# A change to a kernel

A Trainium2 kernel in Tile for eight cores. Each change is traced through the code before it is run; then its result is given, and at the end why.

## The inputs

From the reference program:

~~~python
D_MODEL = 1024
BATCH = 1
SEQ = 512
DEPTH = 1
CHUNK = 64
D_MIX = D_MODEL
D_LRU = D_MIX // 2
D_SGU = D_MIX - D_LRU
LRU_HEADS = 8
LRU_HEAD_DIM = D_LRU // LRU_HEADS
CONV_WIDTH = 4
LRU_C = 8.0
SGU_HEADS = 8
SGU_HEAD_DIM = D_SGU // SGU_HEADS
SGU_BLOCK = 128
N_GROUPS = 4
EXPERTS_PER_GROUP = 8
N_EXPERTS = N_GROUPS * EXPERTS_PER_GROUP
TOP_K = 2
D_EXPERT = D_MODEL // 2
MOE_BLOCK = 512
EPS = 1e-6
kernel_name = "hybrid_rglru_gmlp_hmoe_block"
_drawn_inputs = setup_float32
def setup_float32(seed: int = 0) -> dict:
    key = jax.random.key(0)
    ks = jax.random.split(key, 32)
    f32 = jnp.float32
    L = DEPTH
    nrm = lambda k, shape, scale: jax.random.normal(k, shape, f32) * scale
    gain = lambda k, shape: 1.0 + 0.01 * jax.random.normal(k, shape, f32)
    base = jax.random.uniform(ks[10], (L, D_LRU), f32, 0.9, 0.999) ** (1.0 / LRU_C)
    lru_lambda = jnp.log(base) - jnp.log1p(-base)
    return {
        "x": nrm(ks[0], (BATCH, SEQ, D_MODEL), 1.0),
        "c": nrm(ks[1], (BATCH, D_MODEL), 1.0),
        "ada_w": nrm(ks[2], (L, D_MODEL, 6 * D_MODEL), D_MODEL ** -0.5),
        "ada_b": nrm(ks[3], (L, 6 * D_MODEL), 0.01),
        "norm1_g": gain(ks[4], (L, D_MODEL)),
        "w_in": nrm(ks[5], (L, D_MODEL, 2 * D_MIX), D_MODEL ** -0.5),
        "conv_w": nrm(ks[6], (L, CONV_WIDTH, D_LRU), CONV_WIDTH ** -0.5),
        "conv_b": nrm(ks[7], (L, D_LRU), 0.01),
        "gate_a_w": nrm(ks[8], (L, LRU_HEADS, LRU_HEAD_DIM, LRU_HEAD_DIM), LRU_HEAD_DIM ** -0.5),
        "gate_a_b": nrm(ks[9], (L, D_LRU), 0.01),
        "gate_i_w": nrm(ks[11], (L, LRU_HEADS, LRU_HEAD_DIM, LRU_HEAD_DIM), LRU_HEAD_DIM ** -0.5),
        "gate_i_b": nrm(ks[12], (L, D_LRU), 0.01),
        "lru_lambda": lru_lambda,
        "sgu_ln_g": gain(ks[13], (L, D_SGU)),
        "sgu_ln_b": nrm(ks[14], (L, D_SGU), 0.01),
        "sgu_w": nrm(ks[15], (L, SGU_HEADS, SGU_BLOCK, SGU_BLOCK), SGU_BLOCK ** -0.5),
        "sgu_b": gain(ks[16], (L, SGU_HEADS, SGU_BLOCK)),
        "w_out": nrm(ks[17], (L, D_MIX, D_MODEL), D_MIX ** -0.5),
        "norm2_g": gain(ks[18], (L, D_MODEL)),
        "router_group_w": nrm(ks[19], (L, D_MODEL, N_GROUPS), D_MODEL ** -0.5),
        "router_group_b": nrm(ks[20], (L, N_GROUPS), 0.01),
        "router_expert_w": nrm(ks[21], (L, D_MODEL, N_EXPERTS), D_MODEL ** -0.5),
        "router_expert_b": nrm(ks[22], (L, N_EXPERTS), 0.01),
        "expert_w1": nrm(ks[23], (L, N_EXPERTS, D_MODEL, D_EXPERT), D_MODEL ** -0.5),
        "expert_w3": nrm(ks[24], (L, N_EXPERTS, D_MODEL, D_EXPERT), D_MODEL ** -0.5),
        "expert_w2": nrm(ks[25], (L, N_EXPERTS, D_EXPERT, D_MODEL), D_EXPERT ** -0.5),
        "final_g": gain(ks[26], (D_MODEL,)),
    }
def setup_float32(seed=0):
    import zlib
    import numpy as np
    out = dict(_drawn_inputs(seed))
    spreads = {}
    factors = {'norm1_g': 12.86,
     'conv_b': 28.624,
     'gate_a_b': 64.0,
     'gate_i_b': 195.792,
     'sgu_ln_g': 200.0,
     'sgu_ln_b': 200.0,
     'sgu_b': 64.0,
     'norm2_g': 35.219,
     'router_group_b': 29.417,
     'router_expert_b': 118.173,
     'final_g': 164.374}
    for name, (base, spread) in spreads.items():
        noise = np.random.default_rng([zlib.crc32(name.encode()), seed]).standard_normal(out[name].shape)
        drawn = base * np.exp(spread * noise) if base else spread * noise
        out[name] = __import__('jax').numpy.asarray(drawn.astype(out[name].dtype))
    for name, factor in factors.items():
        out[name] = (out[name] * factor).astype(out[name].dtype)
    return out
def setup_inputs():
    return {k: jnp.asarray(v).astype(jnp.bfloat16) for k, v in setup_float32(0).items()}
~~~

## The kernel

This version passes the check below. Parts that the changes do not touch are left out, as marked.

~~~python
import math
import concourse.bass as bass
from concourse import mybir
BF = mybir.dt.bfloat16
F32 = mybir.dt.float32
ACT = mybir.ActivationFunctionType
OP = mybir.AluOpType
AX = mybir.AxisListType
ENG = mybir.EngineType
EPS = 1e-6
CAP = 72
OFF = 128 - CAP
OV = 2 * CAP - 128
def input_shard_spec():
    ax = ("core_a", "core_b", "hbm")
    return {
        "expert_w1": (None, ax, None, None),
        "expert_w3": (None, ax, None, None),
        "expert_w2": (None, ax, None, None),
        "ada_w": (None, ax, None),
        "c": (None, ax),
        "gate_a_w": (None, ax, None, None),
        "gate_i_w": (None, ax, None, None),
        "sgu_w": (None, ax, None, None),
        "sgu_b": (None, ax, None),
        "conv_w": (None, None, ax),
        "conv_b": (None, ax),
        "gate_a_b": (None, ax),
        "gate_i_b": (None, ax),
        "lru_lambda": (None, ax),
        "sgu_ln_g": (None, ax),
        "sgu_ln_b": (None, ax),
    }
def kernel(tc, ins, outs):
    nc = tc.nc
    ins = {k: v[tuple(slice(None) for _ in v.shape)] for k, v in ins.items()}
    V, S, G, T = nc.vector, nc.scalar, nc.gpsimd, nc.tensor
    with tc.sbuf_pool(name="sb", bufs=1) as pool, tc.psum_pool(name="ps", bufs=8) as pp:
        def sb(name, shape, dt=F32, tag=None):
            return pool.tile(shape, dt, name=name, tag=tag or name)
        def bank(name, dt=F32):
            return pp.tile([128, 512 if dt == F32 else 1024], dt, name=name, tag="bank")
        loads = []
        def after(i, j):
            tc.add_manual_dep(i.ins, j.ins.name, mybir.DependencyInfo(mybir.DependencyClass.Sync, mybir.DependencyReason.DATA))
        def ld(out, in_, depth=None, eng=None):
            i = (eng or nc.sync).dma_start(out=out, in_=in_)
            if depth:
                if len(loads) >= depth:
                    after(i, loads[-depth])
                loads.append(i)
            return i
# ... lines 53 to 55 left out
        Yall = sb("Yall", [128, 8, 128], BF)
        h2a = [sb("h2a%d" % h, [128, 4, 512], BF) for h in range(2)]
        Wd = sb("Wd", [128, 4, 4])
        Yr = [sb("Yr%d" % h, [128, 4, 512], BF) for h in range(2)]
        outA_ = sb("outA", [128, 8, 512], BF)
        outA = [outA_[0:64], outA_[64:128]]
        with tc.collective(replica_groups=[list(range(8))],
                           shared_outs=[modA[:], modB[:], statA[:], Yall[:], h2a[0][:], h2a[1][:], Wd[:],
                                        Yr[0][:], Yr[1][:], outA_[:]],
                           sems=12) as cc, \
                tc.manual_schedule(engines={ENG.SP, ENG.PE, ENG.Activation, ENG.DVE, ENG.Pool}):
            def send(i, dst, src, rep=None, rea=None, sizes=None):
                kw = dict(repeat=rep) if rep else dict(rearrange=rea)
                if sizes:
                    kw["sizes"] = sizes
                return cc.remote_dma_broadcast_einops(dst, src, remote_sem=cc.sems[i], **kw)
            def got(i, inc, dst):
                cc.wait_inc(cc.sems[i], inc, acquire=[dst])
            ccol = sb("ccol", [128, 1], BF)
            ld(ccol[:], ins["c"].rearrange("a p -> p a"))
            ada = sb("ada", [128, 6144], BF)
            ld(ada[:, 0:2048], ins["ada_w"][0][:, 0:2048])
            pidS = nc.sync.partition_id()
            xt = sb("xt", [128, 4, 1024], BF)
            xv = ins["x"][0].rearrange("(n p) d -> p n d", p=128)
            ld(xt[:, 0:2], xv[:, 0:2])
            vecs = sb("vecs", [65, 128], BF)
            chv = sb("chv", [8, 64], BF)
# ... lines 84 to 88 left out
            def small():
                def l(out, in_):
                    ld(out, in_, eng=nc.scalar)
                l(vecs[0:48], ins["ada_b"][0].rearrange("(m p) -> m p", p=128))
                l(vecs[48:56], ins["norm1_g"][0].rearrange("(m p) -> m p", p=128))
                l(vecs[56:64], ins["norm2_g"][0].rearrange("(m p) -> m p", p=128))
                l(vecs[64:65], ins["sgu_b"][0])
            def small2():
                def l(out, in_):
                    ld(out, in_, eng=nc.gpsimd)
                l(chv[0:4], ins["conv_w"][0])
                for i, n in enumerate(("conv_b", "gate_a_b", "gate_i_b", "lru_lambda")):
                    l(chv[4 + i:5 + i], ins[n])
                l(gw[:, 0], ins["gate_a_w"][0, 0])
                l(gw[:, 1], ins["gate_i_w"][0, 0])
                l(sguw[:], ins["sgu_w"][0, 0])
                l(lngb[:, 0], ins["sgu_ln_g"].broadcast_to([128, 64]))
                l(lngb[:, 1], ins["sgu_ln_b"].broadcast_to([128, 64]))
                l(wr[:, :, 0:4], ins["router_group_w"][0].rearrange("(k p) g -> p k g", p=128))
                l(wr[:, :, 4:36], ins["router_expert_w"][0].rearrange("(k p) g -> p k g", p=128))
                l(rb[:, 0:4], ins["router_group_b"].broadcast_to([64, 4]))
                l(rb[:, 4:36], ins["router_expert_b"].broadcast_to([64, 32]))
            win = sb("win", [128, 8, 4, 64], BF)
            wv = ins["w_in"][0].rearrange("(k p) (q c) -> p k q c", p=128, q=4)
            lw = [ld(win[:, k], wv[:, k, :, bass.ds(pidS * 64, 64)]) for k in range(8)]
            ld(xt[:, 2:4], xv[:, 2:4])
            D = 4
            for i in range(4):
                ld(ada[:, 2048 + 1024 * i:3072 + 1024 * i], ins["ada_w"][0][:, 2048 + 1024 * i:3072 + 1024 * i], D)
            wout = sb("wout", [128, 8, 1024], BF)
            for rr in range(4):
                for h in range(2):
                    wo = ins["w_out"][0, 512 * h:512 * h + 512].rearrange("(r c) d -> c r d", c=64)
                    ld(wout[64 * h:64 * h + 64, 2 * rr:2 * rr + 2], wo[:, 2 * rr:2 * rr + 2], D)
            w1, w3, w2 = {}, {}, {}
            def loadw(e, tag1, tag3, gate=None):
                for dst, name, tag in ((w1, "w1", tag1), (w3, "w3", tag3)):
                    t = sb("%s_%d" % (name, e), [128, 8, 512], BF, tag=tag)
                    src = ins["expert_" + name][0, e].rearrange("(k p) f -> p k f", p=128)
                    for i in range(4):
                        ld(t[:, 2 * i:2 * i + 2], src[:, 2 * i:2 * i + 2], D)
                    dst[e] = t
            for e in range(3):
                loadw(e, "w1_%d" % e, "w3_%d" % e)
            wz = sb("wz", [128, 512], BF)
            V.memset(wz[:], 0.0)
            pw = bank("warm")
            def warm(n):
                for i in range(n):
                    T.matmul(pw[:], wz[:, 0:128], wz[:], start=True, stop=True)
            warm(8)
            S.preload_act_table_set("natural_log_exp_and_others")
            th = sb("th", [128, 1])
            S.activation(th[:], ccol[:], ACT.Exp, scale=-1.0)
            small()
            idf = sb("idf", [128, 128])
            G.memset(idf[:], 0.0)
            G.affine_select(out=idf[:], in_=idf[:], compare_op=OP.not_equal, fill=1.0, base=0,
                            pattern=[[-1, 128]], channel_multiplier=1)
            mh = sb("mh", [128, 4])
            V.memset(mh[:], -0.5)
            cst = sb("cst", [128, 2])
            V.memset(cst[:, 0:1], EPS)
            V.memset(cst[:, 1:2], 0.25)
            onesb = sb("onesb", [128, 128], BF)
            V.memset(onesb[:], 1.0)
            selw = sb("selw", [128, 112], BF)
            V.memset(selw[:], 0.0)
            psuv = bank("psuv")
            V.memset(psuv[:], 0.0)
            trib = sb("trib", [128, 128], BF)
            G.affine_select(out=trib[:], in_=onesb[:], compare_op=OP.is_gt, fill=0.0, base=0,
                            pattern=[[1, 128]], channel_multiplier=-1)
            iof = sb("iof", [128, 4, CAP], tag="P")
            iot = sb("iot", [128, 4, CAP], BF)
            iov = sb("iov", [128, 4, OV])
            for e in range(2):
                G.iota(iof[:, e::2], pattern=[[0, 2], [1 - 2 * e, CAP]], base=-256 + e * (CAP - 1), channel_multiplier=0, allow_small_or_imprecise_dtypes=True)
                G.iota(iov[:, e::2], pattern=[[0, 2], [1 - 2 * e, OV]], base=CAP - 1 if e else OFF, channel_multiplier=0, allow_small_or_imprecise_dtypes=True)
            G.tensor_copy(iot[:], iof[:])
            idb = sb("idb", [128, 128], BF)
            V.tensor_copy(idb[:], idf[:])
            sel16 = sb("sel16", [128, 16])
            V.tensor_reduce(out=sel16[:], in_=idf[:].rearrange("p (a b) -> p b a", b=16), axis=AX.X, op=OP.add)
            V.tensor_copy(selw[:, 48:64], sel16[:])
            V.tensor_scalar(th[:], th[:], 1.0, None, OP.add)
            V.reciprocal(th[:], th[:])
            cond2 = sb("cond2", [128, 2], BF)
            V.tensor_mul(cond2[:, 0:1], th[:], ccol[:])
            V.scalar_tensor_tensor(cond2[:, 1:2], th[:], ccol[:], cond2[:, 0:1], OP.mult, OP.subtract)
            psmA = bank("psmA")
            for m in range(16):
                im = T.matmul(psmA[:, 2 * m:2 * m + 2], ada[:, 128 * m:128 * m + 128], cond2[:], start=True, stop=True)
                if m == 0:
                    after(lw[2], im)
            partA = sb("partA", [128, 16])
            V.tensor_reduce(out=partA[:], in_=psmA[:, 0:32].rearrange("p (m t) -> p m t", t=2), axis=AX.X, op=OP.add)
            incA = send(0, modA[:], partA[:], rep="R p f -> S p R f")
            small2()
            warm(3)
            xT = sb("xT", [128, 8, 512], BF)
            ssq = sb("ssq", [128, 4])
            rstd = sb("rstd", [128, 4])
            junk = sb("junk", [128, 1024], BF)
            wp2 = sb("wp2", [128, 1024], BF, tag="hs")
            def turnx(nn, k, eng):
                pst = bank("pst", BF)
                for kk in range(2):
                    for n in range(2):
                        T.transpose(pst[:, 256 * kk + 128 * n:256 * kk + 128 * n + 128],
                                    xt[:, 2 * nn + n, 128 * (k + kk):128 * (k + kk) + 128], idb[:])
                eng(xT[:, k:k + 2, 256 * nn:256 * nn + 256], pst[:, 0:512].rearrange("p (a b) -> p a b", a=2))
            def ssqx(nn, n, eng):
                a = ssq[:, 2 * nn + n:2 * nn + n + 1]
                if eng is V:
                    V.scalar_tensor_tensor(wp2[:], xt[:, 2 * nn + n], 1.0, xt[:, 2 * nn + n], OP.mult, OP.mult, accum_out=a)
                else:
                    S.activation(junk[:], xt[:, 2 * nn + n], ACT.Square, accum_out=a)
            def rstdx(nn):
                r = rstd[:, 2 * nn:2 * nn + 2]
                S.activation(r, ssq[:, 2 * nn:2 * nn + 2], ACT.Ln, scale=1.0 / 1024, bias=cst[:, 0:1])
                S.activation(r, r, ACT.Exp, scale=-0.5)
            for k in range(0, 8, 2):
                turnx(0, k, V.tensor_copy if k != 2 else S.copy)
            ssqx(0, 0, S)
            ssqx(0, 1, S)
            psv = bank("psv", BF)
            T.transpose(psv[:, 0:65], vecs[:], idb[0:65, 0:65])
            cv = sb("cv", [128, 65])
            V.tensor_copy(cv[:], psv[:, 0:65])
            warm(4)
            psv2 = bank("psv2", BF)
            ch = sb("ch", [64, 8])
            winf = win[:].rearrange("p k q c -> p k (q c)")
# ... lines 223 to 226 left out
            got(0, incA, modA[:])
            V.tensor_reduce(out=mA[:], in_=modA[:].rearrange("p r f -> p f r"), axis=AX.X, op=OP.add)
            V.tensor_add(mA[:], mA[:], cv[:, 0:16])
            V.scalar_tensor_tensor(sg1[:], mA[:, 8:16], 1.0, cv[:, 48:56], OP.add, OP.mult)
            def hi(k):
                if k < 3:
                    V.tensor_scalar(wp[:, 0, k], winf[:, k], sg1[:, k:k + 1], None, OP.mult)
                else:
                    S.activation(wp[:, 0, k], winf[:, k], ACT.Copy, scale=sg1[:, k:k + 1])
            def lo(k):
                V.scalar_tensor_tensor(wp[:, 1, k], winf[:, k], sg1[:, k:k + 1], wp[:, 0, k], OP.mult, OP.subtract)
            def uvmm(k, ns):
                for n in ns:
                    for hl in range(2):
                        T.matmul(psuv[:, 128 * n:128 * n + 128], xT[:, k, 128 * n:128 * n + 128], wp[:, hl, k, 128:256],
                                 start=False, stop=(k == 7 and hl == 1), skip_group_check=True)
            psz = [bank("psz%d" % hf) for hf in range(2)]
            def zmm(k, hf):
                for hl in range(2):
                    T.matmul(psz[hf][:, 0:256], wp[:, hl, k, 0:128], xT[:, k, 256 * hf:256 * hf + 256],
                             start=(k == 0 and hl == 0), stop=(k == 7 and hl == 1))
            psR = bank("psR")
            Rb = sb("Rb", [128, 512])
            def rmm(hf):
                for n in (2 * hf, 2 * hf + 1):
                    T.matmul(psR[:, 128 * n:128 * n + 128], rstd[:, n:n + 1].broadcast_to([128, 128]), idf[:], start=True, stop=True)
            hi(0)
            hi(1)
# ... lines 255 to 261 left out
            for k in range(8):
# ... lines 263 to 269 left out
                if k == 5:
                    T.transpose(psv2[0:64, 0:8], chv[:], idb[0:8, 0:8])
            S.copy(Rb[:, 0:256], psR[:, 0:256])
            V.tensor_copy(ch[:], psv2[0:64, 0:8])
            nsp = sb("nsp", [64, 1])
# ... lines 275 to 279 left out
            ssqx(1, 1, V)
            psb2 = bank("psb2")
            for o in (0, 2):
                for k in range(8):
                    T.matmul(psb2[:, 128 + o:130 + o], winf[:, k, 64 * o:64 * o + 128], sh1[:, k], start=(k == 0), stop=(k == 7))
            rstdx(1)
            bch = sb("bch", [128, 4])
            V.tensor_reduce(out=bch[:, 0:2], in_=psb2[:, 128:132].rearrange("p (a b) -> p a b", a=2), axis=AX.X, op=OP.add)
            swk = sb("swk", [64, 1])
            V.tensor_reduce(out=swk[:], in_=ch[:, 0:4], axis=AX.X, op=OP.add)
            V.tensor_scalar(bch[:, 2:3], bch[:, 0:1], -1.0, None, OP.mult)
            cbias = sb("cbias", [64, 1])
# ... lines 292 to 301 left out
            xc = sb("xc", [64, 512])
# ... lines 303 to 308 left out
            Y = sb("Y", [128, 8, 128], BF)
            Yv = Y[:].rearrange("p s (h t) -> p s h t", h=2)
            H = [slice(0, 256), slice(256, 512)]
            def conv(hf):
                c, o = H[hf], 256 * hf
                V.tensor_mul(q[:, 3 + o:259 + o], psz[hf][:, 0:256], Rb[:, c])
                if hf == 0:
                    turnx(1, 0, S.copy)
                    turnx(1, 2, S.copy)
                S.activation(xc[:, c], q[0:64, 3 + o:259 + o], ACT.Identity, scale=ch[:, 3:4], bias=cbias[:])
                for k in range(3):
                    V.scalar_tensor_tensor(xc[:, c], q[0:64, o + k:o + k + 256], ch[:, k:k + 1], xc[:, c], OP.mult, OP.add)
            def geluz(hf):
                c, o = H[hf], 256 * hf
                S.activation(gg[:, c], q[64:128, 3 + o:259 + o], ACT.Gelu_apprx_tanh, bias=bch[64:128, 0:1])
            psgt = [None, None]
            def gatemm(hf):
                c = H[hf]
                psgt[hf] = bank("psgate")
                T.matmul(psgt[hf][0:64, 0:256], gw[:, 0], xcb[:, c], start=True, stop=True)
                T.matmul(psgt[hf][0:64, 256:512], gw[:, 1], xcb[:, c], start=True, stop=True)
            def gatetanh(hf):
                c = H[hf]
                S.activation(tr[:, c], psgt[hf][0:64, 0:256], ACT.Tanh, scale=0.5, bias=hb[:, 0:1])
                S.activation(ti[:, c], psgt[hf][0:64, 256:512], ACT.Tanh, scale=0.5, bias=hb[:, 1:2])
# ... lines 334 to 354 left out
            U, W = slice(0, 64), slice(64, 128)
# ... lines 356 to 453 left out
            mB = sb("mB", [128, 32])
# ... lines 455 to 463 left out
            for k in range(8):
                for hl in range(2):
                    T.matmul(psrb[0:64, 0:36], mBh[:, 8 + k, hl:hl + 1].broadcast_to([128, 64]), wr[:, k],
                             start=(k == 0 and hl == 0), stop=(k == 7 and hl == 1))
            rbias = sb("rbias", [64, 36])
            V.tensor_add(rbias[:], psrb[0:64, 0:36], rb[:])
# ... lines 470 to 475 left out
            h2 = [sb("h2_%d" % h, [64, 512], BF) for h in range(2)]
            psx = [bank("psx%d" % pc) for pc in range(4)]
            pslg = bank("pslg")
            psh = bank("psh", BF)
            for pc in range(4):
                for m in (2 * pc, 2 * pc + 1):
                    for r in range(8):
                        for hl in range(2):
                            T.matmul(psx[pc][:, 64 * (m % 2):64 * (m % 2) + 64], wout[:, r, 128 * m:128 * m + 128],
                                     Yall[:, r, 64 * hl:64 * hl + 64], start=(r == 0 and hl == 0), stop=(r == 7 and hl == 1))
            for pc in range(5):
                ms = slice(2 * pc, 2 * pc + 2)
                if pc < 4:
                    for m in (2 * pc, 2 * pc + 1):
                        V.scalar_tensor_tensor(x2T[:, m], psx[pc][:, 64 * (m % 2):64 * (m % 2) + 64], mB[:, m:m + 1], xTo[:, m], OP.mult, OP.add)
                    for m in (2 * pc, 2 * pc + 1):
                        S.activation(tb[:, 0, m], x2T[:, m], ACT.Copy, scale=sg2[:, m:m + 1])
                    S.activation(sq[:, ms], x2T[:, ms], ACT.Square)
                if pc:
                    for m in (2 * pc - 2, 2 * pc - 1):
                        V.scalar_tensor_tensor(tb[:, 1, m], x2T[:, m], sg2[:, m:m + 1], tb[:, 0, m], OP.mult, OP.subtract)
                if pc < 4:
                    G.tensor_copy(x2b[:, 0, ms], x2T[:, ms])
                    G.tensor_sub(x2b[:, 1, ms], x2T[:, ms], x2b[:, 0, ms])
            for pc in range(4):
                for m in range(2 * pc, 2 * pc + 2):
                    T.matmul(pslg[0:64, 64:65], sq[:, m], onesb[:, 0:1], start=(m == 0), stop=(m == 7), skip_group_check=True)
                for m in range(2 * pc, 2 * pc + 2):
                    T.transpose(psh[0:64, 128 * m:128 * m + 128], tb[:, 0, m], idb[:])
                for k in range(2 * pc, 2 * pc + 2):
                    for hl in range(2):
                        T.matmul(pslg[0:64, 0:36], tb[:, hl, k], wr[:, k], start=False, stop=(k == 7 and hl == 1), skip_group_check=True)
            rs2 = sb("rs2", [64, 1])
            S.activation(rs2[:], pslg[0:64, 64:65], ACT.Ln, scale=1.0 / 1024, bias=cst[0:64, 0:1])
            S.activation(rs2[:], rs2[:], ACT.Exp, scale=-0.5)
            lg = sb("lg", [64, 36])
            V.scalar_tensor_tensor(lg[:], pslg[0:64, 0:36], rs2[:], rbias[:], OP.mult, OP.add)
            iH = S.activation(h2[0][:], psh[0:64, 0:512], ACT.Copy, scale=rs2[:])
            incH = [None, None]
            incH[0] = send(4, h2a[0][:], h2[0][:], rep="R (j p) f -> S (R p) j f", sizes=dict(p=16))
            loadw(3, "xT", "xt")
            w2[2] = sb("w2_2", [128, 4, 1024], BF)
            w2[3] = sb("w2_3", [128, 4, 1024], BF)
            w2[0] = sb("w2_0", [128, 4, 1024], BF, tag="ada")
            w2[1] = sb("w2_1", [128, 4, 1024], BF, tag="wout")
            fg = sb("fg", [64, 1024], BF)
            ld(fg[:], ins["final_g"].unsqueeze(0).broadcast_to([64, 1024]))
            for h in range(2):
                for e in (2, 3, 0, 1):
                    src = ins["expert_w2"][0, e].rearrange("(k p) f -> p k f", p=128)
                    for i in range(2):
                        ld(w2[e][:, 2 * i:2 * i + 2, 512 * h:512 * h + 512], src[:, 2 * i:2 * i + 2, 512 * h:512 * h + 512], D)
            psf = [bank("psf%d" % h) for h in range(3)]
            gm = sb("gm", [64, 1])
            V.tensor_reduce(out=gm[:], in_=lg[:, 0:4], axis=AX.X, op=OP.max)
            gsel = sb("gsel", [64, 4])
            V.tensor_scalar(gsel[:], lg[:, 0:4], gm[:], 1.0, OP.is_ge, OP.subtract)
            ml = sb("ml", [64, 4, 8])
            V.scalar_tensor_tensor(ml[:], gsel[:].unsqueeze(2).broadcast_to([64, 4, 8]), 1e30,
                                   lg[:, 4:36].rearrange("p (g e) -> p g e", g=4), OP.mult, OP.add)
            mlf = ml[:].rearrange("p g e -> p (g e)")
            ngm = sb("ngm", [64, 1])
            V.tensor_scalar(ngm[:], gm[:], -1.0, None, OP.mult)
            t8 = sb("t8", [64, 8])
            V.max(t8[:], mlf)
            eg = sb("eg", [64, 4])
            den = sb("den", [64, 1])
            S.activation(eg[:], lg[:, 0:4], ACT.Exp, bias=ngm[:], accum_out=den[:])
            nt1 = sb("nt1", [64, 1])
            V.tensor_scalar(nt1[:], t8[:, 0:1], -1.0, None, OP.mult)
            ex = sb("ex", [64, 32])
            S.activation(ex[:], mlf, ACT.Exp, bias=nt1[:])
            e2 = sb("e2", [64, 1])
            V.scalar_tensor_tensor(ex[:], mlf, t8[:, 1:2], ex[:], OP.is_ge, OP.mult, accum_out=e2[:])
            V.tensor_mul(den[:], e2[:], den[:])
            V.reciprocal(den[:], den[:])
            Ws = sb("Ws", [64, 8, 4])
            iW = V.tensor_scalar(Ws[:], ex[:].rearrange("p (s e) -> p s e", s=8), den[:], None, OP.mult)
            incW = send(6, Wd[:], Ws[:], rea="R (j p) S f -> S (R p) j f", sizes=dict(p=16))
            S.activation(h2[1][:], psh[0:64, 512:1024], ACT.Copy, scale=rs2[:])
            incH[1] = send(5, h2a[1][:], h2[1][:], rep="R (j p) f -> S (R p) j f", sizes=dict(p=16))
            S.preload_act_table_set("silu_and_others")
            after(loads[41], iH)
            after(loads[42], iW)
            for m in range(8):
                for hl in range(2):
                    for rows, p in ((slice(0, 64), 0),) if m < 4 else ((slice(0, 32), 1), (slice(32, 64), 2)):
                        T.matmul(psf[p][rows, 128 * (m % 4):128 * (m % 4) + 128], x2b[:, hl, m, rows], idb[:], start=(m % 4 == 0 and hl == 0), stop=False, skip_group_check=True)
            warm(14)
            got(6, incW, Wd[:])
            Mb = sb("Mb", [128, 4, 4], BF)
            V.tensor_scalar(Mb[:], Wd[:], 0.0, None, OP.is_gt)
            psp = bank("psp")
            Mf = Mb[:].rearrange("p j e -> p (j e)")
            T.matmul(psp[:, 0:16], trib[:], Mf, start=True, stop=False, skip_group_check=True)
            for j in range(3):
                T.matmul(psp[:, 4 * j + 4:16].rearrange("p (a b) -> p a b", b=4), onesb[:],
                         Mb[:, j:j + 1].broadcast_to([128, 3 - j, 4]), start=False, stop=(j == 2), skip_group_check=True)
            for j in range(4):
                T.matmul(psp[:, 16:20], onesb[:], Mb[:, j], start=False, stop=(j == 3), skip_group_check=True)
            pos = sb("pos", [128, 4, 4], BF)
            posf = pos[:].rearrange("p j e -> p (j e)")
            V.scalar_tensor_tensor(posf, Mf, -256.0, psp[:, 0:16], OP.mult, OP.add)
            P = sb("P", [128, 4, 4, CAP], BF)
            for j in range(4):
                V.tensor_tensor(P[:, j], iot[:], pos[:, j].unsqueeze(2).broadcast_to([128, 4, CAP]), OP.is_equal)
            msk = sb("msk", [128, 4, OV], BF)
            V.tensor_tensor(msk[:], iov[:], psp[:, 16:20].unsqueeze(2).broadcast_to([128, 4, OV]), OP.is_lt)
            Pw = sb("Pw", [128, 4, 2, 128], BF, tag="win")
            Po = sb("Po", [128, 4, 2, OV], BF)
            for j in range(4):
                Pv = P[:, j].rearrange("p (a b) c -> p a b c", b=2)
                Wv = Wd[:, j].rearrange("p (a b) -> p a b", b=2)
                G.tensor_mul(Pw[:, j, :, 0:CAP], Pv[:, :, 0], Wv[:, :, 0:1].broadcast_to([128, 2, CAP]))
                G.tensor_mul(Pw[:, j, :, CAP:128], Pv[:, :, 1, OV:CAP], Wv[:, :, 1:2].broadcast_to([128, 2, CAP - OV]))
                G.tensor_mul(Po[:, j], Pv[:, :, 1, 0:OV], Wv[:, :, 1:2].broadcast_to([128, 2, OV]))
                G.tensor_add(Pw[:, j, :, OFF:CAP], Pw[:, j, :, OFF:CAP], Po[:, j])
            def win_(e):
                o = 128 * (e // 2) + OFF * (e % 2)
                return slice(o, o + CAP)
            XT = sb("XT", [128, 8, 256], BF, tag="wp")
            def gath(k, j, psg):
                for e in range(4):
                    T.matmul(psg[:, win_(e)], h2a[k // 4][:, j, 128 * (k % 4):128 * (k % 4) + 128], P[:, j, e],
                             start=(j == 0 and e == 0), stop=(j == 3), skip_group_check=True)
            def gout(k, psg):
                if k % 2:
                    V.tensor_scalar(XT[:, k], psg[:, 0:256], mB[:, 8 + k:9 + k], None, OP.add)
                else:
                    S.activation(XT[:, k], psg[:, 0:256], ACT.Identity, bias=mB[:, 8 + k:9 + k])
            got(4, incH[0], h2a[0][:])
            pg = [bank("psg") for k in range(4)]
            for j in range(4):
                for k in range(4):
                    gath(k, j, pg[k])
            for k in range(4):
                gout(k, pg[k])
            got(5, incH[1], h2a[1][:])
            for k in range(4, 8):
                psg = bank("psg")
                for j in range(4):
                    gath(k, j, psg)
                gout(k, psg)
            at = [sb("at%d" % e, [128, 4, CAP], BF) for e in range(4)]
            for e in range(4):
                ps1 = bank("ps1")
                ps3 = bank("ps3")
                for w, ps in ((w1, ps1), (w3, ps3)):
                    for fc in range(4):
                        for k in range(8):
                            T.matmul(ps[:, CAP * fc:CAP * fc + CAP], w[e][:, k, 128 * fc:128 * fc + 128], XT[:, k, win_(e)],
                                     start=(k == 0), stop=(k == 7))
                if e == 0:
                    PT = sb("PT", [128, 2, 512], BF, tag="gg")
                    for s in range(2):
                        psT = bank("psT", BF)
                        for j in range(4):
                            T.transpose(psT[:, 128 * j:128 * j + 128], Pw[:, j, s], idb[:])
                        S.copy(PT[:, s], psT[:, 0:512])
                sl = sb("sl%d" % (e % 2), [128, 4, CAP], tag="xc" if e % 2 else "q")
                S.activation(sl[:].rearrange("p a b -> p (a b)"), ps1[:, 0:4 * CAP], ACT.Silu)
                ov = slice(OFF, CAP) if e % 2 == 0 else slice(0, OV)
                V.tensor_mul(sl[:, :, ov], sl[:, :, ov], msk[:, e].unsqueeze(1).broadcast_to([128, 4, OV]))
                V.tensor_mul(at[e][:].rearrange("p a b -> p (a b)"), sl[:].rearrange("p a b -> p (a b)"), ps3[:, 0:4 * CAP])
            S.preload_act_table_set("natural_log_exp_and_others")
            yT = sb("yT", [128, 8, 256], BF, tag="w1_0")
            ye = sb("ye", [128, 2, 1024], BF, tag="w3_0")
            Yp = [sb("Yp%d" % h, [128, 4, 512], BF, tag="w%d_1" % (1 + 2 * h)) for h in range(2)]
            def down(ms):
                for m in ms:
                    ps2 = bank("ps2")
                    for e in range(4):
                        for fc in range(4):
                            T.matmul(ps2[:, win_(e)], w2[e][:, fc, 128 * m:128 * m + 128], at[e][:, fc],
                                     start=(e == 0 and fc == 0), stop=(fc == 3), skip_group_check=True)
                    if m % 2:
                        V.tensor_scalar(yT[:, m], ps2[:, 0:256], mB[:, 24 + m:25 + m], None, OP.mult)
                    else:
                        S.activation(yT[:, m], ps2[:, 0:256], ACT.Copy, scale=mB[:, 24 + m:25 + m])
            def turn(h):
                for s in range(2):
                    pst2 = bank("pst2", BF)
                    for m in range(4):
                        T.transpose(pst2[:, 128 * m:128 * m + 128], yT[:, 4 * h + m, 128 * s:128 * s + 128], idb[:])
                    (V.tensor_copy if s % 2 else S.copy)(ye[:, s, 512 * h:512 * h + 512], pst2[:, 0:512])
            incR = [None, None, None]
            def comb(h, js):
                for j in js:
                    psc = bank("psc")
                    for s in range(2):
                        T.matmul(psc[:], PT[:, s, 128 * j:128 * j + 128], ye[:, s, 512 * h:512 * h + 512], start=(s == 0), stop=(s == 1))
                    if j == 3 and h == 1:
                        V.tensor_copy(Yp[h][:, j, 0:256], psc[:, 0:256])
                        S.copy(Yp[h][:, j, 256:512], psc[:, 256:512])
                    else:
                        (V.tensor_copy if j % 2 else S.copy)(Yp[h][:, j], psc[:])
                    if h == 1 and j % 2:
                        i = j // 2
                        incR[1 + i] = send(8 + 3 * i, Yr[1][:, 2 * i:2 * i + 2], Yp[1][:, 2 * i:2 * i + 2], rea="R (S p) j f -> S (R p) j f", sizes=dict(p=16))
                if h == 0 and j == 3:
                    incR[0] = send(7, Yr[0][:], Yp[0][:], rea="R (S p) j f -> S (R p) j f", sizes=dict(p=16))
            down(range(6))
            turn(0)
            down(range(6, 8))
            comb(0, (0, 1))
            turn(1)
            comb(0, (2, 3))
            comb(1, range(4))
            fs = sb("fs", [64, 4])
            xo = sb("xo", [64, 512], tag="mul")
            ob = sb("ob", [128, 512], BF)
            got(7, incR[0], Yr[0][:])
            for j in range(4):
                T.matmul(psf[0][0:64], selw[:, 48 - 16 * j:112 - 16 * j], Yr[0][:, j], start=False, stop=(j == 3), skip_group_check=True)
            S.activation(junk[0:64, 0:512], psf[0][0:64], ACT.Square, accum_out=fs[:, 0:1])
            V.tensor_mul(xo[:], psf[0][0:64], fg[:, 0:512])
            V.tensor_scalar(fs[:, 1:2], fs[:, 0:1], 1.0 / 1024, EPS, OP.mult, OP.add)
            incO = []
            R2 = [slice(0, 32), slice(32, 64)]
            for i in range(2):
                got(8 + 3 * i, incR[1 + i], Yr[1][:, 2 * i:2 * i + 2])
                for j in range(2):
                    T.matmul(psf[1 + i][R2[i]], selw[:, 48 - 16 * j:80 - 16 * j], Yr[1][:, 2 * i + j], start=False, stop=(j == 1), skip_group_check=True)
            for i in range(2):
                rows = R2[i]
                S.activation(junk[rows, 0:512], psf[1 + i][rows], ACT.Square, accum_out=fs[rows, 2:3])
                S.activation(fs[rows, 2:3], fs[rows, 2:3], ACT.Ln, scale=1.0 / 1024, bias=fs[rows, 1:2])
                S.activation(fs[rows, 2:3], fs[rows, 2:3], ACT.Exp, scale=-0.5)
                if i:
                    S.activation(ob[64:96], xo[rows], ACT.Copy, scale=fs[rows, 2:3])
                V.scalar_tensor_tensor(ob[64 * i + 32:64 * i + 64], psf[1 + i][rows], fs[rows, 2:3], fg[rows, 512:1024], OP.mult, OP.mult)
                if not i:
# ... lines 708 to 710 left out
            for i in range(2):
                got(9 + i, incO[i], outA[i])
                for h in range(2):
                    nc.sync.dma_start(out=ov[i, h], in_=outA_[64 * i + 32 * h:64 * i + 32 * h + 32])
~~~

## The check

Each version is built for the chip and then run in the instruction-level simulator with its race detector on. The run must end, and the outputs must be finite and agree with the reference within bounds. A version can fail by a data race, a semaphore race, a deadlock, NaN or inf, wrong values, a read of memory that it has not written, or a refusal by the build. The simulator fills memory that was never written with NaN and refuses most reads of bytes that still belong to an earlier tile. Tile gives a tile its slot at its first write; tiles of one tag take their slots in the order in which the code first writes them, while other ready work may be reordered; a deadlock over slots is found when the kernel is built.

## Change 1, to the kernel above

~~~diff
--- before.py
+++ after.py
@@ -11,6 +11,7 @@
 CAP = 72
 OFF = 128 - CAP
 OV = 2 * CAP - 128
+LIM = CAP
 def input_shard_spec():
     ax = ("core_a", "core_b", "hbm")
     return {
@@ -166,6 +167,10 @@
                 G.iota(iof[:, e::2], pattern=[[0, 2], [1 - 2 * e, CAP]], base=-256 + e * (CAP - 1), channel_multiplier=0, allow_small_or_imprecise_dtypes=True)
                 G.iota(iov[:, e::2], pattern=[[0, 2], [1 - 2 * e, OV]], base=CAP - 1 if e else OFF, channel_multiplier=0, allow_small_or_imprecise_dtypes=True)
             G.tensor_copy(iot[:], iof[:])
+            io8 = sb("io8", [1, 8])
+            G.iota(io8[:], pattern=[[64, 8]], base=0, channel_multiplier=0, allow_small_or_imprecise_dtypes=True)
+            one8 = sb("one8", [1, 8])
+            V.memset(one8[:], 1.0)
             idb = sb("idb", [128, 128], BF)
             V.tensor_copy(idb[:], idf[:])
             sel16 = sb("sel16", [128, 16])
@@ -581,11 +586,28 @@
                 V.tensor_tensor(P[:, j], iot[:], pos[:, j].unsqueeze(2).broadcast_to([128, 4, CAP]), OP.is_equal)
             msk = sb("msk", [128, 4, OV], BF)
             V.tensor_tensor(msk[:], iov[:], psp[:, 16:20].unsqueeze(2).broadcast_to([128, 4, OV]), OP.is_lt)
+            cnt = sb("cnt", [128, 20])
+            V.tensor_copy(cnt[:], psp[:, 0:20])
+            lim = sb("lim", [128, 4])
+            for e in range(2):
+                V.tensor_scalar(lim[:, e::2], cnt[:, 17 - e:20:2], float(CAP), -1.0, OP.min, OP.mult)
+            V.tensor_scalar(lim[:], lim[:], 128.0, float(LIM), OP.add, OP.min)
+            kept = sb("kept", [128, 4, 4])
+            V.tensor_tensor(kept[:], cnt[:, 0:16].rearrange("p (j e) -> p j e", j=4), lim[:].unsqueeze(1).broadcast_to([128, 4, 4]), OP.is_lt)
+            Wm = sb("Wm", [128, 4, 4])
+            V.tensor_mul(Wm[:], Wd[:], kept[:])
+            over = sb("over", [128, 4])
+            V.tensor_sub(over[:], cnt[:, 16:20], lim[:])
+            nrf = sb("nrf", [1, 2])
+            V.tensor_reduce(out=nrf[:, 0:1], in_=over[0:1], axis=AX.X, op=OP.max)
+            V.scalar_tensor_tensor(io8[:], io8[:], nrf[:, 0:1], one8[:], OP.is_lt, OP.mult, accum_out=nrf[:, 1:2])
+            nri = sb("nri", [1, 1], mybir.dt.int32)
+            V.tensor_copy(nri[:], nrf[:, 1:2])
             Pw = sb("Pw", [128, 4, 2, 128], BF, tag="win")
             Po = sb("Po", [128, 4, 2, OV], BF)
             for j in range(4):
                 Pv = P[:, j].rearrange("p (a b) c -> p a b c", b=2)
-                Wv = Wd[:, j].rearrange("p (a b) -> p a b", b=2)
+                Wv = Wm[:, j].rearrange("p (a b) -> p a b", b=2)
                 G.tensor_mul(Pw[:, j, :, 0:CAP], Pv[:, :, 0], Wv[:, :, 0:1].broadcast_to([128, 2, CAP]))
                 G.tensor_mul(Pw[:, j, :, CAP:128], Pv[:, :, 1, OV:CAP], Wv[:, :, 1:2].broadcast_to([128, 2, CAP - OV]))
                 G.tensor_mul(Po[:, j], Pv[:, :, 1, 0:OV], Wv[:, :, 1:2].broadcast_to([128, 2, OV]))
@@ -637,9 +659,79 @@
                 ov = slice(OFF, CAP) if e % 2 == 0 else slice(0, OV)
                 V.tensor_mul(sl[:, :, ov], sl[:, :, ov], msk[:, e].unsqueeze(1).broadcast_to([128, 4, OV]))
                 V.tensor_mul(at[e][:].rearrange("p a b -> p (a b)"), sl[:].rearrange("p a b -> p (a b)"), ps3[:, 0:4 * CAP])
+            Yov = sb("Yov", [128, 4, 1024], BF, tag="w3_0")
+            for j in range(4):
+                G.memset(Yov[:, j], 0.0)
+            nr = nc.values_load(nri[0:1, 0:1], engines=(ENG.DVE, ENG.PE, ENG.Activation, ENG.Pool, ENG.SP), min_val=0, max_val=8)
+            with tc.If(nr > 0):
+                posx = sb("posx", [128, 4, 4])
+                io64 = sb("io64", [128, 64], tag="iov")
+                G.iota(io64[:], pattern=[[1, 64]], base=0, channel_multiplier=0, allow_small_or_imprecise_dtypes=True)
+                V.tensor_scalar(posx[:], Wd[:], 0.0, 1e6, OP.is_gt, OP.mult)
+                V.tensor_add(posx[:], posx[:], cnt[:, 0:16].rearrange("p (j e) -> p j e", j=4))
+                V.tensor_sub(posx[:], posx[:], lim[:].unsqueeze(1).broadcast_to([128, 4, 4]))
+                V.tensor_scalar(posx[:], posx[:], 1e6, None, OP.subtract)
+                fA = sb("fA", [128, 4096], BF, tag="xt")
+                fB = sb("fB", [128, 4096], BF, tag="w1_0")
+                PTf = sb("PTf", [128, 2, 512], BF, tag="w1_1")
+                wf = [sb("wf%d" % i, [128, 4096], BF, tag=t) for i, t in enumerate(("w1_2", "w3_2", "xT"))]
+                XTf = fA[:, 0:2048].rearrange("p (k c) -> p k c", k=8)
+                yTf = fA[:, 2048:4096].rearrange("p (k c) -> p k c", k=8)
+                yef = fB[:, 0:2048].rearrange("p (s d) -> p s d", s=2)
+                Pf = fB[:, 2048:3072].rearrange("p (j c) -> p j c", j=4)
+                Pwf = fB[:, 3072:4096].rearrange("p (j c) -> p j c", j=4)
+                slf = sb("slf", [128, 256], tag="q")
+                atf = sb("atf", [128, 256], BF, tag="xc")
+                with tc.For_i(0, nr, 1):
+                    for j in range(4):
+                        V.tensor_tensor(Pf[:, j].rearrange("p (e c) -> p e c", e=4), io64[:].unsqueeze(1).broadcast_to([128, 4, 64]),
+                                        posx[:, j].unsqueeze(2).broadcast_to([128, 4, 64]), OP.is_equal)
+                        V.tensor_tensor(Pwf[:, j].rearrange("p (e c) -> p e c", e=4), Pf[:, j].rearrange("p (e c) -> p e c", e=4),
+                                        Wd[:, j].unsqueeze(2).broadcast_to([128, 4, 64]), OP.mult)
+                    V.tensor_scalar(posx[:], posx[:], 64.0, None, OP.subtract)
+                    for k in range(8):
+                        pf = bank("pf")
+                        for j in range(4):
+                            T.matmul(pf[:, 0:256], h2a[k // 4][:, j, 128 * (k % 4):128 * (k % 4) + 128], Pf[:, j], start=(j == 0), stop=(j == 3))
+                        V.tensor_scalar(XTf[:, k], pf[:, 0:256], mB[:, 8 + k:9 + k], None, OP.add)
+                    for e in range(4):
+                        nc.sync.dma_start(out=wf[0][:].rearrange("p (k f) -> p k f", k=8), in_=ins["expert_w1"][0, e].rearrange("(k p) f -> p k f", p=128))
+                        nc.sync.dma_start(out=wf[1][:].rearrange("p (k f) -> p k f", k=8), in_=ins["expert_w3"][0, e].rearrange("(k p) f -> p k f", p=128))
+                        nc.sync.dma_start(out=wf[2][:].rearrange("p (k f) -> p k f", k=4), in_=ins["expert_w2"][0, e].rearrange("(k p) f -> p k f", p=128))
+                        pf1, pf3 = bank("pf1"), bank("pf3")
+                        for w, ps in ((wf[0], pf1), (wf[1], pf3)):
+                            for fc in range(4):
+                                for k in range(8):
+                                    T.matmul(ps[:, 64 * fc:64 * fc + 64], w[:, 512 * k + 128 * fc:512 * k + 128 * fc + 128], XTf[:, k, 64 * e:64 * e + 64],
+                                             start=(k == 0), stop=(k == 7))
+                        S.activation(slf[:], pf1[:, 0:256], ACT.Silu)
+                        V.tensor_mul(atf[:], slf[:], pf3[:, 0:256])
+                        for m in range(8):
+                            pf2 = bank("pf2")
+                            for fc in range(4):
+                                T.matmul(pf2[:, 0:64], wf[2][:, 1024 * fc + 128 * m:1024 * fc + 128 * m + 128], atf[:, 64 * fc:64 * fc + 64],
+                                         start=(fc == 0), stop=(fc == 3))
+                            V.tensor_scalar(yTf[:, m, 64 * e:64 * e + 64], pf2[:, 0:64], mB[:, 24 + m:25 + m], None, OP.mult)
+                    for s in range(2):
+                        for h in range(2):
+                            pt = bank("ptf", BF)
+                            for m in range(4):
+                                T.transpose(pt[:, 128 * m:128 * m + 128], yTf[:, 4 * h + m, 128 * s:128 * s + 128], idb[:])
+                            V.tensor_copy(yef[:, s, 512 * h:512 * h + 512], pt[:, 0:512])
+                        pt = bank("ptf", BF)
+                        for j in range(4):
+                            T.transpose(pt[:, 128 * j:128 * j + 128], Pwf[:, j, 128 * s:128 * s + 128], idb[:])
+                        V.tensor_copy(PTf[:, s], pt[:, 0:512])
+                    for j in range(4):
+                        for h in range(2):
+                            pc = bank("pcf")
+                            for s in range(2):
+                                T.matmul(pc[:], PTf[:, s, 128 * j:128 * j + 128], yef[:, s, 512 * h:512 * h + 512], start=(s == 0), stop=(s == 1))
+                            V.tensor_add(Yov[:, j, 512 * h:512 * h + 512], Yov[:, j, 512 * h:512 * h + 512], pc[:])
             S.preload_act_table_set("natural_log_exp_and_others")
-            yT = sb("yT", [128, 8, 256], BF, tag="w1_0")
-            ye = sb("ye", [128, 2, 1024], BF, tag="w3_0")
+            yy = sb("yy", [128, 4096], BF, tag="w1_0")
+            yT = yy[:, 0:2048].rearrange("p (k c) -> p k c", k=8)
+            ye = yy[:, 2048:4096].rearrange("p (s d) -> p s d", s=2)
             Yp = [sb("Yp%d" % h, [128, 4, 512], BF, tag="w%d_1" % (1 + 2 * h)) for h in range(2)]
             def down(ms):
                 for m in ms:
@@ -657,18 +749,14 @@
                     pst2 = bank("pst2", BF)
                     for m in range(4):
                         T.transpose(pst2[:, 128 * m:128 * m + 128], yT[:, 4 * h + m, 128 * s:128 * s + 128], idb[:])
-                    (V.tensor_copy if s % 2 else S.copy)(ye[:, s, 512 * h:512 * h + 512], pst2[:, 0:512])
+                    (V.tensor_copy if s % 2 and not h else S.copy)(ye[:, s, 512 * h:512 * h + 512], pst2[:, 0:512])
             incR = [None, None, None]
             def comb(h, js):
                 for j in js:
                     psc = bank("psc")
                     for s in range(2):
                         T.matmul(psc[:], PT[:, s, 128 * j:128 * j + 128], ye[:, s, 512 * h:512 * h + 512], start=(s == 0), stop=(s == 1))
-                    if j == 3 and h == 1:
-                        V.tensor_copy(Yp[h][:, j, 0:256], psc[:, 0:256])
-                        S.copy(Yp[h][:, j, 256:512], psc[:, 256:512])
-                    else:
-                        (V.tensor_copy if j % 2 else S.copy)(Yp[h][:, j], psc[:])
+                    V.tensor_add(Yp[h][:, j], psc[:], Yov[:, j, 512 * h:512 * h + 512])
                     if h == 1 and j % 2:
                         i = j // 2
                         incR[1 + i] = send(8 + 3 * i, Yr[1][:, 2 * i:2 * i + 2], Yp[1][:, 2 * i:2 * i + 2], rea="R (S p) j f -> S (R p) j f", sizes=dict(p=16))
~~~

### Trace

1. Hunks in order.
   - `LIM = CAP`: a constant, 72.
   - `io8`, `one8`: two [1,8] fp32 tiles, filled by Pool and DVE.
   - After `msk`: `cnt`, `lim`, `kept`, `Wm`, `over`, `nrf`, `nri`; reads bank `psp`; `Wv` now comes from `Wm`.
   - After the expert loop: `Yov` (tag `w3_0`), `values_load`, and an `If` holding a `For_i`. Its tiles are on tags `iov`, `xt`, `w1_0`, `w1_1`, `w1_2`, `w3_2`, `xT`, `q`, `xc`, plus a new tile `posx` and rotating banks.
   - `yT` and `ye` become halves of `yy` (tag `w1_0`).
   - `turn`: one copy moves from DVE to ScalarE. `comb`: every evacuation becomes a DVE add with `Yov`.

2. Is `cnt` what its readers expect? `psp[:, 0:16]` is built from `trib`, kept where column minus row is above 0, so it holds exclusive prefixes. The `j` loop adds earlier blocks. `psp[:, 16:20]` uses `onesb` with 128 columns, so totals stand on every partition. The five groups share one bank under a single `start=True`, as before. `V.tensor_copy(cnt[:], psp[:, 0:20])` covers exactly the 20 columns written.

3. `lim` by hand. For e=0, `lim[:, 0::2]` takes `cnt[:, 17:20:2]`, columns 17 and 19; for e=1, `16:20:2` gives 16 and 18. Two columns each, the partner's total. With a partner of 40: min(40,72)·(−1) = −40, then +128 = 88, min 72 gives 72. With a partner of 70: 58. All four columns are written before the in-place `OP.add, OP.min`.

4. Does `kept` change a weight that was right? A token with prefix 30 and limit 72 keeps its weight. A token is dropped only when prefix ≥ lim. If an even expert has 50 and its partner 72, lim is 56 and all 50 are kept; for the odd one lim is min(78,72)=72, also all kept. Whenever each total is at most 72 and the pair's sum at most 128, own ≤ 128 − partner and own ≤ 72, so nothing is dropped and `Wm` equals `Wd`. Tokens dropped otherwise must be returned by the loop (step 8).

5. Trip count. `over[0:1]` is a [1,4] row at partition 0, fully written by `V.tensor_sub`. The maximum goes to `nrf[:, 0:1]`. `io8` is 0, 64, ..., 448; the count of values below the maximum is ceil(max/64). With maximum −20: 0 < −20 is false, the sum is 0. With 10: 1. With 440, the largest (512 tokens less a limit of 72; a limit of 56 gives 456): 8 values, within `max_val=8`. The accumulator sums the products, as `e2` does in the existing code. Both operands are fp32 at partition 0, and each `nrf` column is written before use. `nri` is int32 written from whole numbers, and Tile orders the `values_load` readers after that DVE write.

6. Slots. `Yov` is 4·1024·2 = 8192 bytes and takes `w3_0` from expert 0's `w3` (8·512·2 = 8192). Does the Pool memset race with expert 0's matmuls? The release of the old tile depends on its accessors, so the memset waits for PE; PE needs nothing from `Yov` first. The old `ye` no longer asks for `w3_0`, so `Yov` keeps it until `comb`. Tag `w1_0` goes from `w1[0]` to `fB` to `yy` in code order; `yy` is first written in `down`, after the `If`.
   `w1_1` goes from `w1[1]` to `PTf` to `Yp0`; `w3_1` goes straight to `Yp1`. `w1_2`, `w3_2`, `xT` (expert 3's `w1`) and `xt` (expert 3's `w3`) are read last by the expert loop, ahead of the `If`. `q` held `sl0` and `xc` held `sl1`; their last readers are the `at[e]` multiplies. `io64` needs 64·4 = 256 bytes; `iov` had 4·16·4 = 256, last read by `msk`. No tag has a later tile that an earlier instruction awaits.

7. Banks. Three `psf` banks stay open until the end, leaving five of eight. The body needs `pf1` and `pf3` together, then `pf2`; single banks elsewhere. Five suffice. Could a `start=True` there clear `psf` bits? The Trainium skill's page on PSUM confines the clearing to the output's own bank and quadrants, and live tiles hold different banks. So `psf` keeps its partial sums. In `pf1` four groups of 64 columns run one after another, each closed before the next start, ending at 256 of 512 columns.

8. Loop body arithmetic, in case it is entered. `posx` = 1e6·M + prefix − lim − 1e6: below 2^24, so exact. A selected token has prefix − lim, an unselected one about −1e6. Trip 0 matches 0..63, then 64 is subtracted; the last trip (7) covers 448..511. Kept tokens are negative and never match. `XTf` is 8·256 = 2048 elements, `yTf` the other 2048; `fB` splits 2048+1024+1024 = 4096. Slices `XTf[:, k, 64e:64e+64]` and `Pwf[:, j, 128s:...]` agree with e·64+c ordering. `PTf` and `yef` are written before the combine matmuls. Silu is in the set loaded earlier.
   `wf` tiles are single-buffered: expert e+1's DMA overwrites what expert e's matmuls read. Tile tracks that dependency, and the loop edge is a full barrier.

9. Control flow inside the collective and manual schedule. Are `cc` waits crossed? `got(5)` precedes the `If` and the first `send(7)` follows it, so no `got` lies within. Every core has its own `nr`, so a core with extra trips only delays its peers at `got(7)`. The listed engines are the five that the body uses. Loop back-edges reset Tile's own semaphores; the `cc` ones have no instruction in the body. The Trainium skill does not say more about this combination, and no printed line forbids it.

10. Skipped body. `fA`, `fB` and the rest then stay unwritten, but nothing after the `If` reads them; `Yov` is zeroed by four memsets outside it. So `comb` reads defined bytes: j 0..3 times columns 512h to 512h+512 covers all 1024.

11. `comb`: `V.tensor_add(Yp, psc, Yov)` has one PSUM input and one SBUF input, within VectorE's limit of one PSUM tensor; the bf16 output is in SBUF. Removing the split copy at j=3, h=1 leaves that whole tile written by the add. `send` follows the writes and Tile supplies the edge. The `turn` change only swaps engines on a PSUM read.

12. Names and space. The names `pc`, `pt`, `w` overwrite none read later. Growth is about ten tiles of 4 to 80 bytes, under 1 KiB with padding. The total cannot be formed from the printed lines.

13. Weighing. No certain fault was met. The riskiest new access is `yy` taking `w1_0` after the conditional `fB`, closed by code-order first writes and the release edges; `Yov` is closed by the unconditional memsets. What remains is builder treatment of `If` and `For_i` under the manual schedule, which no line contradicts. The forecast is a pass, with ordinary values equal to the earlier ones.

Verdict before the run: it passes the check (chance of passing: 75 in 100).

### Result

The version deadlocked.

~~~text
concourse.bass_interp.DeadlockException: Deadlock detected!
Tile pf_1600 (needed by I-1563, BassTileConditionalBlock from kernel.py::666) is waiting for a slot of tag 'bank' of pool 'ps' (bufs=8); only 3 of that tag's slots are held (by psf0_976, psf1_977, psf2_978), but this control-flow block can't start until as many are free as its body uses.
If the tiles on a line above must be live at the same time, raise bufs= for their tag or give some of them another tag.
Core 0, ins I-2192, InstLoadActFuncSet from kernel.py::731 deadlocked waiting for instruction I-1563, BassTileConditionalBlock from kernel.py::666 to start in instruction I-2192
Core 0, ins I-2197, InstMatmult from kernel.py::741 deadlocked waiting for instruction I-1563, BassTileConditionalBlock from kernel.py::666 to start in instruction I-2197
Core 0, ins I-2197, InstMatmult from kernel.py::741 deadlocked waiting for instruction I-2189, InstMatmult from kernel.py::729 to start in instruction I-2197
Core 0, ins I-2198, InstMatmult from kernel.py::741 deadlocked waiting for instruction I-2197, InstMatmult from kernel.py::741 to start in instruction I-2198
Core 0, ins I-2198, InstMatmult from kernel.py::741 deadlocked waiting for instruction I-2189, InstMatmult from kernel.py::729 to start in instruction I-2198
Core 0, ins I-2199, InstMatmult from kernel.py::741 deadlocked waiting for instruction I-2198, InstMatmult from kernel.py::741 to start in instruction I-2199
Core 0, ins I-2201, InstMatmult from kernel.py::741 deadlocked waiting for instruction I-2200, 
~~~

## Trying a fix

The message says that the `If` (I-1563) cannot start: the three `psf` tiles hold 3 of 8 `bank` slots and the body uses more than the 5 left; `pf_1600` is the tile named. I-2192, I-2197 and the rest only wait behind the block. `psf` is written before the experts and read after `comb`, so the 3 never come free earlier. One trip written by the change calls `bank` 62 times: 8 `pf`, 8 `pf1`/`pf3`, 32 `pf2`, 6 `ptf`, 8 `pcf`. Only two must be live together, but independent ones, such as successive `pf`, can take separate slots, likely up to all 8. The repair must cap the body at 5. Naming three fp32 banks and one bf16 bank above the loop caps it at 4.

~~~diff
--- before.py
+++ after.py
@@ -683,4 +683,6 @@
                 slf = sb("slf", [128, 256], tag="q")
                 atf = sb("atf", [128, 256], BF, tag="xc")
+                fb = [bank("fb%d" % i) for i in range(3)]
+                fbt = bank("fbt", BF)
                 with tc.For_i(0, nr, 1):
                     for j in range(4):
@@ -691,5 +693,5 @@
                     V.tensor_scalar(posx[:], posx[:], 64.0, None, OP.subtract)
                     for k in range(8):
-                        pf = bank("pf")
+                        pf = fb[k % 3]
                         for j in range(4):
                             T.matmul(pf[:, 0:256], h2a[k // 4][:, j, 128 * (k % 4):128 * (k % 4) + 128], Pf[:, j], start=(j == 0), stop=(j == 3))
@@ -699,5 +701,5 @@
                         nc.sync.dma_start(out=wf[1][:].rearrange("p (k f) -> p k f", k=8), in_=ins["expert_w3"][0, e].rearrange("(k p) f -> p k f", p=128))
                         nc.sync.dma_start(out=wf[2][:].rearrange("p (k f) -> p k f", k=4), in_=ins["expert_w2"][0, e].rearrange("(k p) f -> p k f", p=128))
-                        pf1, pf3 = bank("pf1"), bank("pf3")
+                        pf1, pf3 = fb[0], fb[1]
                         for w, ps in ((wf[0], pf1), (wf[1], pf3)):
                             for fc in range(4):
@@ -708,5 +710,5 @@
                         V.tensor_mul(atf[:], slf[:], pf3[:, 0:256])
                         for m in range(8):
-                            pf2 = bank("pf2")
+                            pf2 = fb[m % 3]
                             for fc in range(4):
                                 T.matmul(pf2[:, 0:64], wf[2][:, 1024 * fc + 128 * m:1024 * fc + 128 * m + 128], atf[:, 64 * fc:64 * fc + 64],
@@ -715,9 +717,9 @@
                     for s in range(2):
                         for h in range(2):
-                            pt = bank("ptf", BF)
+                            pt = fbt
                             for m in range(4):
                                 T.transpose(pt[:, 128 * m:128 * m + 128], yTf[:, 4 * h + m, 128 * s:128 * s + 128], idb[:])
                             V.tensor_copy(yef[:, s, 512 * h:512 * h + 512], pt[:, 0:512])
-                        pt = bank("ptf", BF)
+                        pt = fbt
                         for j in range(4):
                             T.transpose(pt[:, 128 * j:128 * j + 128], Pwf[:, j, 128 * s:128 * s + 128], idb[:])
@@ -725,5 +727,5 @@
                     for j in range(4):
                         for h in range(2):
-                            pc = bank("pcf")
+                            pc = fb[(2 * j + h) % 3]
                             for s in range(2):
                                 T.matmul(pc[:], PTf[:, s, 128 * j:128 * j + 128], yef[:, s, 512 * h:512 * h + 512], start=(s == 0), stop=(s == 1))
~~~

The body now asks for 4 `bank` slots and 3 + 4 = 7 fit in 8, so the block can start. Each reuse of a bank waits for its last reader: `slf` and `atf` have read `fb[0]` and `fb[1]` before `pf2` overwrites them. SBUF does not grow. The new risk is tiles named in the `If` but first written in the loop, as `fA` already is. A later fault in registers or control flow under the manual schedule could still have been hidden. Chance of passing: 77 in 100.

The patched version passed the check.

The pass bears out that capping the body at 4 `bank` slots cures the build deadlock; it was not run on a chip. It does not show how many slots the first body counted, nor whether any core entered the loop, so the order of reuse in `fb` is argued, not proven. Given up is overlap: all 6 transpose groups of a trip share `fbt`, each waiting for the previous copy. No other tag of the body needs mending.

## Why change 1 failed

The deciding rule comes from the message: a block "can't start until as many are free as its body uses". Straight-line code asks for one slot at a time and can go on when an earlier tile is released; a block has to have its whole demand first. Before the change the `psf` tiles were held just the same, but no printed control-flow block had to reserve slots.

The wait is a cycle. The `psf` slots are released only after matmuls fed by `Yr`, which `send` fills from `Yp`, which `comb` builds from `Yov`, which the block updates.

On a chip. The build stops while the instructions are being ordered, so no program exists and nothing reaches a chip.

The trace in hindsight. Step 7 failed: "The body needs `pf1` and `pf3` together, then `pf2`; single banks elsewhere. Five suffice." It found the three held `psf` banks, then counted peak live tiles as if the body were straight-line code. It never asked how a conditional block obtains its slots. Setting the `bank` calls of the body against the five free slots would have raised the question.

Step 6 checked only the SBUF tags, so its conclusion about tags did not reach `bank`, where the block awaits slots that only code after it frees.

Step 5 also miscounts. An excess of 440 gives 7 values of `io8`, since 448 is not below it; 456, from a limit of 56, gives 8. The bound `max_val=8` still holds.

The skipping of the body in step 10 and the arithmetic of step 8 are not what stopped the build, and the patched version leaves both as they were.

To carry over. When tiles are first made inside a Tile `If` or `For_i`, do not rely on the peak of live tiles. The message does not print how the body's use is counted, so a safe count, perhaps larger than what is needed, is all tiles of each tag in the body, against the slots left by tiles that stay live across the block. Make and reuse a fixed few if they do not fit.
